# A change to a kernel

A Trainium2 kernel in raw Bass. Each change is traced through the code before it is run; then its result is given, and at the end why.

## The inputs

From the reference program:

~~~python
D_MODEL = 1024
BATCH = 1
SEQ = 2048
DEPTH = 1
D_MIX = D_MODEL
HG_HEADS = 4
HG_DK = 64
HG_DV = 64
HG_WIDTH = HG_HEADS * HG_DV
HG_CHUNK = 64
POOL_WINDOWS = (2, 4, 8, 16)
POOL_GROUPS = len(POOL_WINDOWS)
POOL_GDIM = 64
POOL_WIDTH = POOL_GROUPS * POOL_GDIM
ATT_HEADS = 8
ATT_KV_HEADS = 2
ATT_HDIM = 64
ATT_WIDTH = ATT_HEADS * ATT_HDIM
WINDOW = 128
ATT_BLOCK = WINDOW
D_FF = 2816
CONV_WIDTH = 3
EPS = 1e-6
IN_COLS = (HG_HEADS * HG_DK, HG_HEADS * HG_DK, HG_WIDTH, HG_WIDTH, POOL_WIDTH,
           ATT_WIDTH, ATT_KV_HEADS * ATT_HDIM, ATT_KV_HEADS * ATT_HDIM)
IN_SPLITS = tuple(int(s) for s in np.cumsum(IN_COLS)[:-1])
D_IN = sum(IN_COLS)
kernel_name = 'hymba_style_hybrid_block'
_drawn_inputs = setup_inputs
def setup_inputs(seed: int = 0) -> dict:
    key = jax.random.key(seed)
    ks = jax.random.split(key, 20)
    def nrm(k, shape, scale):
        return jax.random.normal(k, shape, jnp.float32) * scale
    return {
        'x': nrm(ks[0], (BATCH, SEQ, D_MODEL), 1.0),
        'c': nrm(ks[1], (BATCH, D_MODEL), 1.0),
        'w_ada': nrm(ks[2], (DEPTH, D_MODEL, 6 * D_MODEL), D_MODEL ** -0.5),
        'b_ada': nrm(ks[3], (DEPTH, 6 * D_MODEL), 0.01),
        'g_pre_mix': 1.0 + nrm(ks[4], (DEPTH, D_MODEL), 0.1),
        'g_post_mix': 1.0 + nrm(ks[5], (DEPTH, D_MODEL), 0.1),
        'w_in': nrm(ks[6], (DEPTH, D_MODEL, D_IN), D_MODEL ** -0.5),
        'hg_lb_logits': nrm(ks[7], (DEPTH, HG_HEADS * HG_DK), 1.0),
        'hg_norm': 1.0 + nrm(ks[8], (DEPTH, HG_DV), 0.1),
        'pool_w': nrm(ks[9], (DEPTH, POOL_GROUPS, POOL_GDIM, POOL_GDIM), POOL_GDIM ** -0.5),
        'pool_scale': 1.0 + nrm(ks[10], (DEPTH, POOL_WIDTH), 0.1),
        'attn_sinks': nrm(ks[11], (DEPTH, ATT_HEADS), 1.0),
        'w_out': nrm(ks[12], (DEPTH, D_MIX, D_MODEL), D_MIX ** -0.5),
        'g_pre_ffn': 1.0 + nrm(ks[13], (DEPTH, D_MODEL), 0.1),
        'g_post_ffn': 1.0 + nrm(ks[14], (DEPTH, D_MODEL), 0.1),
        'w_up': nrm(ks[15], (DEPTH, D_MODEL, 2 * D_FF), D_MODEL ** -0.5),
        'conv_w': nrm(ks[16], (DEPTH, CONV_WIDTH, 2 * D_FF), CONV_WIDTH ** -0.5),
        'conv_b': nrm(ks[17], (DEPTH, 2 * D_FF), 0.01),
        'w_down': nrm(ks[18], (DEPTH, D_FF, D_MODEL), D_FF ** -0.5),
    }
def setup_inputs(seed=0):
    import zlib
    import numpy as np
    out = dict(_drawn_inputs(seed))
    spreads = {}
    factors = {'b_ada': 3.644, 'attn_sinks': 8.0, 'conv_b': 8.0}
    for name, (base, spread) in spreads.items():
        noise = np.random.default_rng([zlib.crc32(name.encode()), seed]).standard_normal(out[name].shape)
        drawn = base * np.exp(spread * noise) if base else spread * noise
        out[name] = jnp.asarray(drawn.astype(out[name].dtype))
    for name, factor in factors.items():
        out[name] = (out[name] * factor).astype(out[name].dtype)
    return out
~~~

## The kernel

This version passes the check below. Parts that the changes do not touch are left out, as marked.

~~~python
import concourse.bass as bass
from concourse import mybir
from contextlib import ExitStack
P = 128
D = 1024
S = 2048
BT = 512
NB = S // BT
TT = BT // P
KD = D // P
DIN = 2048
FF = 2816
# ... lines 13 to 25 left out
U_IN, U_OUT = 16, 8
OFF_OUT = U_IN
OUT_K = ((4, 5), (6, 7), (0, 1), (2, 3))
NS = (2, 2, 2, 2, 3)
NF = len(NS)
LG = NF - 1
ST0 = tuple(sum(NS[:f]) for f in range(NF))
STEPS = sum(NS)
# ... lines 34 to 43 left out
DN_K = ((0, 1), (2,), (3, 4), (5,))
class Plan:
    def __init__(self, per_group):
        self.up, self.down, n = {}, {}, U_IN + U_OUT
        for f in range(NF):
            for i in range(NS[f]):
                for u in range(4):
                    self.up[f, i, u], n = n, n + 1
# ... lines 52 to 54 left out
        self.down[LG] = n
        self.units = n + 8
        self.up_of = {n: key for key, n in self.up.items()}
        self.dn_of = {self.down[f] + q: (f, q) for f in range(LG) for q in range(per_group)}
    def width(self, n):
        return 512 * len(DN_K[(n - self.down[LG]) % 4]) if n >= self.down[LG] else 1024
FIRST, REST = Plan(4), Plan(7)
assert FIRST.units % RING == 0
def row_of(n):
    if n < U_IN + U_OUT:
        return n
    if n in FIRST.up_of:
        return REST.up[FIRST.up_of[n]]
# ... lines 68 to 70 left out
    return REST.down[LG] + n - FIRST.down[LG]
def kept(n):
    return sum(row_of(m) is not None for m in range(n % RING, n + 1, RING))
def pair_of(n):
    if n in FIRST.up_of:
        f, i, u = FIRST.up_of[n]
        return (U_IN + U_OUT) // 2 + 2 * (ST0[f] + i) + u // 2, u % 2
    if n >= FIRST.down[LG]:
        v = n - FIRST.down[LG]
        return (U_IN + U_OUT) // 2 + 2 * STEPS + v // 2, v % 2
# ... lines 81 to 92 left out
def before(b):
    if not b:
        return 0, 0, 0
    return FIRST.units + (b - 1) * REST.units, Y_ADDS0 + (b - 1) * Y_ADDS, 6 * LG + (b - 1) * 7 * LG
Y_SUMS0 = (LG - 1) * 8
Y_ADDS0 = Y_SUMS0 + 8
Y_SUMS = 2 * len(ADDS) + (LG - 1) * 14
# ... lines 100 to 103 left out
        return ("y_copied", 4 * q + t + 1) if f == 0 else ("y_added", (f - 1) * 8 + 4 * q + t + 1)
    if f == 0:
        return ("y_copied", b * 8 + (2 * COPIES.index(q) + t + 1)) if q in COPIES else ("y_added", y0 + 2 * ADDS.index(q) + t + 1)
    return "y_added", y0 + (2 * len(ADDS) + (f - 1) * 14 + 2 * q + t + 1)
def final(b, t, n):
    return evac(b, LG - 1, FINAL[t // 2 * 2, n], t % 2) if b else evac(b, LG - 1, n, t)
E_IN = U_IN
EVACS = E_IN + 4 * STEPS
G_BANKS = (4, 7, 4, 7)
ADA_SETS = 6 * D // 512
ADA_PRE = 4
ADA_AFTER = {1: 4, 3: 5, 5: 6, 6: 7, 7: 8, 8: 9, 9: 10, 10: 11}
ADA_SLOT = ((0, 1), (2, 3), (4, 5), (6, 7), (0, 1), (2, 3), (8, 0), (1, 3), (8, 0), (1, 3), (7, 9), (0, 1))
ADA_BANK = 3
ADA_FIRST = (0, 2, 1, 3)
FILL_BANK = 7
FILL = {0: (13, 4, 8), 1: (14, 0, 2), 2: (14, 2, 5), 3: (14, 5, 8), 4: (15, 0, 2), 5: (15, 2, 4), 6: (15, 4, 6), 7: (15, 6, 8)}
def ada_use(e, h):
# ... lines 122 to 128 stand in the diff
    def __call__(self, ins):
        self.n += 1
        ins.then_inc(self.sem, 1)
        self.eng.wait_ge(self.sem, self.base + self.n)
def hymba_block(nc, x, c, w_ada, b_ada, g_pre_mix, g_post_mix, w_in, hg_norm, pool_w, pool_scale,
                attn_sinks, w_out, g_pre_ffn, g_post_ffn, w_up, conv_w, conv_b, w_down, out):
    fp32, f32r, bf16 = mybir.dt.float32, mybir.dt.float32r, mybir.dt.bfloat16
    i32 = mybir.dt.int32
    ALU = mybir.AluOpType
    ACT = mybir.ActivationFunctionType
    AX = mybir.AxisListType.X
    ds = bass.ds
    x_d = x.rearrange("b s d -> (b s) d")
    out_d = out.rearrange("b s d -> (b s) d")
    w_ada_d = w_ada.rearrange("l (k p) n -> p (l k) n", p=P)
    w_in_d = w_in.rearrange("l (k p) n -> p (l k) n", p=P)
    w_out_d = w_out.rearrange("l (k p) n -> p (l k) n", p=P)
    w_up_d = w_up.rearrange("l (k p) n -> p (l k) n", p=P)
# ... lines 147 to 149 left out
    with ctx:
        def sb(name, shape, dt=fp32, at=ctx):
            return at.enter_context(nc.sbuf_tensor(name, shape, dt))
        def sem(name):
            return ctx.enter_context(nc.semaphore(name))
# ... lines 155 to 239 left out
        wide.close()
        ZR = sb("ZR", [P, 2, 2 * TT, P // 2], fp32, early)
        early.close()
        late = ExitStack()
        SM = sb("SM", [P, 3, 4, WIN], fp32, late)
        PT = sb("PT", [P, 2, 2, 4, P], fp32, late)
        late.close()
        res = ExitStack()
        XR = sb("XR", [P, TT, D], fp32, res)
        res.close()
        mix.close()
        ffn = ExitStack()
        def fb(name, shape, dt=fp32):
            return sb(name, shape, dt, ffn)
        XN_ = fb("XN_place", [P, TT, D])
        pTh = fb("pTh", [P, 2, 7, 256], f32r)
        pTl = fb("pTl", [P, 2, 7, 256], f32r)
        Y = fb("Y", [P, TT, D])
# ... lines 258 to 264 stand in the diff
        sb("PV_place", [P, 2, 16 + BT], fp32, pre)
        AWQK = sb("AWQK", [P, 4, 512], fp32, pre)
        sb("B_A_place", [P, 2 * BT + TT * HH * P], fp32, pre)
        stage = sb("stage", [P, 3, P], fp32, pre)
        PW32 = sb("PW32", [P, 2, 64], fp32, pre)
        sb("VH_rest_place", [P, 512], fp32, pre)
        AWT = sb("AWT", [P, 4, 512], fp32, pre)
        pre.close()
        gk = ExitStack()
        AWG = sb("AWG", [P, 4, 512], fp32, gk)
        AWO = sb("AWO", [P, 4, 512], fp32, gk)
        gk.close()
        by512 = lambda y: y.rearrange("p (k n) -> p k n", n=512)
        AW = (by512(XT[:, 0:2, :].rearrange("p t d -> p (t d)")), by512(XT[:, 2:4, :].rearrange("p t d -> p (t d)")),
              AWA[:], AQ[:], by512(ZB[:].rearrange("p a n -> p (a n)")),
              AWZ[:], AWQK[:], AWT[:], AWG[:], AWO[:])
        DG = lambda i: AWZ[:, (i + 2) % 4, :]
        RB = lambda e: G[:, e % 4 // 2, (e % 2) * 512:(e % 2) * 512 + 512]
        ada_bank = lambda e: ADA_FIRST.index(e) if e < ADA_PRE else ADA_BANK
        ada_turn = lambda e: ADA_FIRST.index(e) if e < ADA_PRE else e
        unit_bank = lambda u, first: FILL_BANK if u >= 12 else u % ADA_BANK if first else u % RING
        ps = ctx.enter_context(nc.psum_tensor("ps", [P, 8, 512], fp32))
        names = """ada0 ada1 ada2 ada3 ada4 ada5 ada6 ada7 ada8 ada9 ada_taken ada_col ident_ready params2 mod_read ab_ready next_loaded next_sq next_r raw0 raw1 w_hi w_lo unit_done ada_mm params const_ready stage_tr stage_taken cact_ready dg_ready
          g_mm g_taken x_loaded out_stored prep_r xn_ready prep_tr t32_ready t32_hi xn_high y_read t32_split acc_taken softplus logk k_ready qk_ready
          b_ready q_softplus q_sub q_exp q_ready bexp qe_ready kdd kdexp kd_ready lev_sub lev_exp z_ready level_mm level_taken
          tok_tr tok_taken dstate_mm state_ready pool_ready pool_mm intra_mm hgo_mm hgo_taken oss_ready or_ready g_softplus g_sub g_exp o_squared o_ready hgt_tr
          k_copied att_hi att_lo p_norm p_norm_a recip vd_ready p_masked s_mm row_max probs es_ready p_tr p_copied pv_mm tile_done half_ready premul fin_r fin_done edges_ready tap_done conv_done gelu_done
# ... lines 292 to 297 stand in the diff
            width = FIRST.width(n)
            hi, lo = (flat3(w(n % RING))[:, 0:width] for w in (wh, wl))
            if n in FIRST.dn_of:
                return XN[:, FIRST.dn_of[n][1], :], hi, lo
            pair, half = pair_of(n)
            if n in FIRST.up_of or n < OFF_OUT:
                return raw[:, pair % 2, :, half * P:half * P + P], wh(n % RING), wl(n % RING)
            return flat3(raw[:, pair % 2, :, :])[:, half * 1024:half * 1024 + width], hi, lo
        def sum_place(n):
            f, q = REST.dn_of[n]
            return XN[:, SUM_AT[q], :], flat3(wh(slot_of(1, n))), flat3(wl(slot_of(1, n)))
        block = ctx.enter_context(nc.Block())
        @block.sync
        def _(sp):
            def rows(dst, p0, src, n):
                sp.dma_start(stage[p0:p0 + n, dst, :], src.rearrange("l (r q) -> (l r) q", q=P)).then_inc(s["params"], 16)
            def load(slot, src, kt):
                sp.dma_start(raw[:, slot, 0:kt, :], src).then_inc(s[f"raw{slot}"], 16)
# ... lines 316 to 374 left out
            def load_quarter(f, r):
                par, half = r % 2, r // 2
                j0 = 2 * ST0[f]
# ... lines 378 to 387 left out
            def store_out(b, last=False):
                for t in range(TT - 1 if last else TT):
                    sp.wait_ge(s["fin_done"], b * 8 + TT + t + 1)
                    sp.dma_start(out_d[ds(b * BT + t * P, P), :], XT[:, t, :]).then_inc(s["out_stored"], 16)
                for h in range(2 if last else 0):
# ... lines 393 to 395 left out
            def first_block():
# ... lines 397 to 447 left out
                def load_last(p):
                    rows_ = 2 * ST0[LG] + 3 * (p % 2)
                    pair, _ = pair_of(FIRST.down[LG] + 2 * p)
                    sp.dma_start(by512(flat3(raw[:, pair % 2, :, :])[:, 0:1536]),
                                 w_down_d[:, rows_:rows_ + 3, (p // 2) * 512:(p // 2) * 512 + 512]).then_inc(s[f"raw{pair % 2}"], 16)
                for n in range(OFF_OUT + U_OUT, FIRST.units):
                    sp.wait_ge(s["w_lo"], n + 1)
                    keep(n)
                    if n in FIRST.up_of:
                        f, i, u = FIRST.up_of[n]
                        k = 2 * (ST0[f] + i) + u // 2 + 2
                        if u % 2:
                            load_up(k) if k < 2 * STEPS else load_last(k - 2 * STEPS)
                        if 0 < f < LG and i == 0 and u == 3:
                            for r in range(4):
                                load_quarter(f, r)
                        if f == LG and i == 0 and u == 2:
                            load_next(0)
                    elif n >= FIRST.down[LG]:
                        p = (n - FIRST.down[LG]) // 2
                        if (n - FIRST.down[LG]) % 2 and p + 2 < 4:
# ... lines 469 to 477 left out
            def later_block(b, last):
# ... lines 479 to 487 left out
                for n in range(OFF_OUT + SLOTS, REST.units):
# ... lines 489 to 491 left out
                    if n in REST.up_of and b == 1:
                        f, i, u = REST.up_of[n]
                        if f < LG and i == 0 and u == 2:
# ... lines 495 to 500 left out
                    if n == REST.up[LG, 0, 2] and not last:
                        if b == 1:
                            sp.wait_ge(s["w_lo"], FIRST.units + 4 * LG)
                        load_next(b)
                for u in range(0 if last else SLOTS):
                    sp.wait_ge(s["unit_done"], ub_ + (REST.units + u - SLOTS + 1))
                    fetch(b + 1, u)
                store_out(b, last)
# ... lines 509 to 514 left out
        def _(pool):
# ... lines 516 to 568 left out
            def differ(f, turn, out_, a, c):
                for r in (a, c):
                    pool.wait_ge(s[f"dq{r}"], 16 * (LG + f + 1))
# ... lines 572 to 574 left out
            for f in range(LG):
# ... lines 576 to 584 left out
        def _(pe):
# ... lines 586 to 624 left out
            def one_block(b, first, last=False):
                plan = FIRST if first else REST
                ub_, eb_, tb = before(b)[0], b * EVACS, b * 20 + 8
                def weights(n):
                    if first:
                        pe.wait_ge(s["w_hi"], n + 1)
                        pe.wait_ge(s["w_lo"], n + 1)
                    elif b == 1 and is_sum(n):
                        f, q = REST.dn_of[n]
                        pe.wait_ge(s["w_hi"], FIRST.units + 4 * f + SUMS.index(q) + 1)
                        pe.wait_ge(s["w_lo"], FIRST.units + 4 * f + SUMS.index(q) + 1)
                    else:
                        pe.wait_ge(s[f"pair{slot_of(b, n)}"], 16 * fetched(b, n))
                def k_tile(slot, k, bank):
                    w = wh(slot)[:, k, :]
                    mm(ps[:, bank, :], w, hTh[:, k, :], start=(k == 0), stop=False)
                    mm(ps[:, bank, :], w, hTl[:, k, :], start=False, stop=False)
                    ins = mm(ps[:, bank, :], wl(slot)[:, k, :], hTh[:, k, :], start=False, stop=(k == KD - 1))
                    if k == KD - 1:
                        ins.then_inc(s["unit_done"], 1)
                def mixed(k, t):
# ... lines 646 to 656 stand in the diff
                            mm(ps[:, 4 * n + t, :], h, flat(wh, j), start=f, stop=False)
                            mm(ps[:, 4 * n + t, :], l, flat(wh, j), start=False, stop=False)
                            ins = mm(ps[:, 4 * n + t, :], h, flat(wl, j), start=False, stop=e)
                        if last and t < TT - 1:
                            ins.then_inc(s["tile_done"], 1)
                    ins.then_inc(s["unit_done"], 1)
                def k_tiles(u, k0, k1, halfway=None):
                    if k0 == 0:
                        weights(u)
                        if u > 12:
                            pe.wait_ge(s["acc_taken"], eb_ + u)
                        elif u == 12:
                            pe.wait_ge(s["level_taken"], b * 13 + 11)
                        elif first and u >= ADA_BANK:
                            pe.wait_ge(s["acc_taken"], u - ADA_BANK + 1)
                        elif not first and u >= RING:
                            pe.wait_ge(s["acc_taken"], eb_ + (u - RING + 1))
                    for k in range(k0, k1):
# ... lines 675 to 775 left out
                def tokens_v():
                    pe.wait_ge(s["acc_taken"], eb_ + 6)
                    token_major((0, 1), [two_tiles(UT, 0, g) for g in range(2)])
                def tokens_va():
                    pe.wait_ge(s["acc_taken"], eb_ + 8)
# ... lines 781 to 784 left out
                def tokens_g():
                    pe.wait_ge(s["acc_taken"], eb_ + 10)
# ... lines 787 to 809 left out
                pe.wait_ge(s["acc_taken"], eb_ + 12)
# ... lines 811 to 881 left out
                for x_ in range(8):
                    if x_ == 2:
                        pe.wait_ge(s["acc_taken"], eb_ + 14)
# ... lines 885 to 891 left out
                def out_unit(u):
# ... lines 893 to 896 left out
                    elif u < 4:
                        pe.wait_ge(s["t32_split"], tb + 2 * (i - 1))
                    product_tm(OFF_OUT + u, u // 4, OUT_K[i], 0, mixed, i == 0, i == 3,
                               None)
                def last_out_units():
                    flat = lambda w, v, j: w(slot_of(b, OFF_OUT + v)).rearrange("p k n -> p (k n)")[:, j * 512:j * 512 + 512]
                    for t in range(TT):
                        for v in (6, 7):
                            if t == 0:
                                weights(OFF_OUT + v)
                            for j, k in enumerate(OUT_K[v % 4]):
                                h, l = mixed(k, t)
                                mm(ps[:, 4 + t, :], h, flat(wh, v, j), start=False, stop=False)
                                mm(ps[:, 4 + t, :], l, flat(wh, v, j), start=False, stop=False)
                                ins = mm(ps[:, 4 + t, :], h, flat(wl, v, j), start=False, stop=(v == 7 and j == 1))
                            if t == TT - 1:
                                ins.then_inc(s["unit_done"], 1)
                            elif v == 7:
# ... lines 915 to 924 left out
                pe.wait_ge(s["acc_taken"], eb_ + E_IN)
# ... lines 926 to 941 left out
                last_out_units()
                def last_tile(k):
                    mm(ps[:, k, 3 * P:4 * P], XT[:, TT - 1, k * P:k * P + P], XN[:, TT - 1, 0:P],
                       start=True, stop=True).then_inc(s["prep_tr"], 1)
                for t in range(TT):
                    pe.wait_ge(s["xn_ready"], b * 8 + 4 + t + 1)
                    for k in range(4):
                        if t == TT - 1:
                            last_tile(k)
                        else:
                            transposed(k, k, (t,))
                    if t == 1:
                        pe.wait_ge(s["y_read"], b + 1)
                        for k in range(4, KD):
                            transposed(k, k, range(2))
                    if t == 2:
                        for k in range(4, KD):
                            transposed(k, k, (t,))
# ... lines 960 to 972 stand in the diff
                        for k in range(KD):
                            k_tile(slot_of(b, n), k, u)
                def first_two_up_units():
                    n = plan.up[0, 0, 0]
                    for k in range(KD + 1):
# ... lines 978 to 984 stand in the diff
                        if k:
                            k_tile(slot_of(b, n + 1), k - 1, 1)
                def up_tile(n, k):
                    slot = slot_of(b, n)
                    mm(ps[:, 0, :], wh(slot)[:, k, :], hTh[:, k, :], start=(k == 0), stop=False)
                    mm(ps[:, 0, :], wl(slot)[:, k, :], hTh[:, k, :], start=False, stop=False)
                    pe.wait_ge(s["t32_split"], tb + (4 + k + 1))
                    ins = mm(ps[:, 0, :], wh(slot)[:, k, :], hTl[:, k, :], start=False, stop=(k == KD - 1))
                    if k == KD - 1:
                        ins.then_inc(s["unit_done"], 1)
                def plain_half(f, half):
                    units = [FIRST.down[f] + 2 * half + par for par in range(2)]
                    for i in range(2):
                        for par, n in enumerate(units):
                            if i == 0:
                                weights(n)
                            pe.wait_ge(s["p_ready"], 2 * (ST0[f] + i) + par + 1)
                            w_hi_, w_lo_ = (flat3(w(n % RING))[:, i * 512:i * 512 + 512] for w in (wh, wl))
                            for t in range(TT):
                                if i == 0 and par == 0:
                                    if half:
                                        name, count = evac(0, f, 0, t)
                                    elif f:
                                        name, count = evac(0, f - 1, 1, t)
                                    else:
                                        name, count = "t32_ready", tb + 12
                                    pe.wait_ge(s[name], count)
                                h, l = hidden(2 * i + par, t)
                                mm(ps[:, 4 + t, :], h, w_hi_, start=(i == 0 and par == 0), stop=False)
                                mm(ps[:, 4 + t, :], l, w_hi_, start=False, stop=False)
                                ins = mm(ps[:, 4 + t, :], h, w_lo_, start=False, stop=(i == 1 and par == 1))
                                if i == 1 and par == 1 and t < TT - 1:
                                    ins.then_inc(s["dn_tile"], 1)
                            if i == 1:
                                ins.then_inc(s["unit_done"], 1)
                def down_unit(f, q):
                    n = REST.down[f] + q
                    weights(n)
                    for t in range(2):
# ... lines 1024 to 1030 stand in the diff
                        tok = slice(t * P, t * P + P)
                        bank = BANK[q] + t
                        for k in range(2):
                            pe.wait_ge(s["p_ready"], b * (2 * STEPS) + (2 * (ST0[f] + k) + (1 if LEFT[q] < 3 else 2)))
                            h, l = pTh[:, k, LEFT[q], tok], pTl[:, k, LEFT[q], tok]
                            w_hi_, w_lo_ = (flat3(w(slot_of(b, n)))[:, k * 512:k * 512 + 512] for w in (wh, wl))
                            mm(ps[:, bank, :], h, w_hi_, start=(k == 0 and q < 3), stop=False, skip_group_check=True)
                            mm(ps[:, bank, :], l, w_hi_, start=False, stop=False, skip_group_check=True)
                            ins = mm(ps[:, bank, :], h, w_lo_, start=False, stop=(k == 1), skip_group_check=True)
                        if t == 0:
                            ins.then_inc(s["dn_tile"], 1)
                    ins.then_inc(s["unit_done"], 1)
                def hidden(k, t):
# ... lines 1044 to 1049 stand in the diff
                            if u == 0:
                                pe.wait_ge(s["xn_ready"], b * 8 + 12)
                                pe.wait_ge(s["y_added"], before(b)[1] + (Y_SUMS0 if first else Y_SUMS))
                            for k in range(4) if u == 0 else (2 * (u - late) + 2, 2 * (u - late) + 3):
# ... lines 1054 to 1065 stand in the diff
                            else:
                                pe.wait_ge(s["t32_ready"], tb + 20)
# ... lines 1068 to 1074 stand in the diff
                        weights(n)
                    for t in range(TT):
                        for i, n in enumerate(units):
                            for j, k in enumerate(DN_K[2 + i]):
                                h, l = hidden(k, t)
                                w_hi_, w_lo_ = (flat3(w(slot_of(b, n)))[:, j * 512:j * 512 + 512] for w in (wh, wl))
                                mm(ps[:, 4 + t, :], h, w_hi_, start=False, stop=False)
                                mm(ps[:, 4 + t, :], l, w_hi_, start=False, stop=False)
                                ins = mm(ps[:, 4 + t, :], h, w_lo_, start=False, stop=(i == 1))
                            if t == TT - 1:
                                ins.then_inc(s["unit_done"], 1)
                            elif i == 1:
                                ins.then_inc(s["tile_done"], 1)
                first_two_up_units()
                up_units(0, 0, (2, 3))
                up_units(0, 1, range(4))
                for f in range(1, NF):
                    up_units(f, 0, (0, 1))
# ... lines 1093 to 1095 left out
                    for i in range(1, NS[f]):
# ... lines 1097 to 1103 left out
        def _(act):
            act.preload_act_table_set("natural_log_exp_and_others")
            def high(n):
                src, hi, _ = split_place(n)
                act.activation(hi, src, ACT.Copy).then_inc(s["w_hi"], 1)
# ... lines 1109 to 1118 left out
            def ada_take(e):
                act.wait_ge(s["ada_mm"], ada_turn(e) + 1)
                act.activation(RB(e), ps[:, ada_bank(e), :], ACT.Copy).then_inc(s["ada_taken"], 1)
# ... lines 1122 to 1149 left out
            def one_block(b, first, last=False):
                plan = FIRST if first else REST
                ub_, eb_, tb = before(b)[0], b * EVACS, b * 20 + 8
# ... lines 1153 to 1165 left out
                def sum_high(n):
# ... lines 1167 to 1174 left out
                    act.activation(hi, src, ACT.Copy).then_inc(s["w_hi"], 1)
                def modulation(u):
                    if first and u in ADA_AFTER:
# ... lines 1178 to 1180 left out
                        act.activation(MOD[:, 16 + 4 * i:20 + 4 * i], ps[:, ADA_BANK, 0:4], ACT.Copy).then_inc(s["mod_read"], 1)
# ... lines 1182 to 1193 left out
                def to32(q, src, scale=None, bias=None):
                    act.wait_ge(s["t32_split"], tb + (q - 1))
                    if scale is None:
                        ins = act.activation(T32[:, q % 2, :], src, ACT.Copy)
                    elif bias is None:
# ... lines 1199 to 1206 left out
                def take(e, dst):
                    act.activation(dst, ps[:, unit_bank(e, first), :], ACT.Copy).then_inc(s["acc_taken"], 1)
# ... lines 1209 to 1216 left out
                act.wait_ge(s["acc_taken"], eb_ + 2)
# ... lines 1218 to 1233 left out
                act.wait_ge(s["acc_taken"], eb_ + 4)
# ... lines 1235 to 1252 left out
                def token_tile(x_, dst):
                    act.wait_ge(s["tok_tr"], b * 7 + x_ + 1)
                    act.activation(dst, ps[:, 6 + x_ % 2, :], ACT.Copy).then_inc(s["tok_taken"], 1)
# ... lines 1256 to 1261 left out
                act.wait_ge(s["acc_taken"], eb_ + 7)
                level_exp(1)
                for kv in range(2):
                    for ph in range(2):
                        act.activation(KT[64 * ph:64 * ph + 64, kv, WIN:], F[64 * kv:64 * kv + 64, 0, :], ACT.Copy)\
# ... lines 1267 to 1294 left out
                def probs_copy(x_):
# ... lines 1296 to 1298 left out
                    act.activation(PT[:, x_ % 2, 1].rearrange("p n q -> p (n q)"), ps[:, 4, :], ACT.Copy)\
# ... lines 1300 to 1306 left out
                def att_high(x_):
                    t, hh = x_ % 4, x_ // 4
                    act.wait_ge(s["pv_mm"], b * 8 + x_ + 1)
                    act.activation(ATT[:, t, 0, 2 * hh:2 * hh + 2, :].rearrange("p j (c q) -> p j c q", c=2),
                                   ps[:, 5:7, 0:128].rearrange("p c (j q) -> p j c q", j=2), ACT.Copy)\
# ... lines 1312 to 1368 left out
                if first:
                    for i in range(4):
# ... lines 1371 to 1373 left out
                        act.activation(G[:, i // 2, (i % 2) * 512:(i % 2) * 512 + 512], ps[:, G_BANKS[i], :], ACT.Copy)\
# ... lines 1375 to 1405 left out
                    prep(1, k)
                for u in (2, 3):
                    refill(OFF_OUT + U_OUT + u)
                def up_step(f, i):
                    st_ = ST0[f] + i
                    m, jb = b * (4 * STEPS) + 4 * st_, b * (2 * STEPS) + 2 * st_
                    def take_up(u):
                        n = plan.up[f, i, u]
                        act.wait_ge(s["unit_done"], ub_ + (n + 1))
                        col = 2 * st_ + (u % 2) + NFF * (u // 2)
                        if jb + u % 2 > 1:
                            act.wait_ge(s["prod_ready"], jb - 1 + u % 2)
                        act.wait_ge(s["edges_ready"], b + 1)
                        for cols, bias in ((slice(2, BT), CW[:, 3, col:col + 1]), (slice(0, 1), EG[:, 0, col:col + 1]),
                                           (slice(1, 2), EG[:, 1, col:col + 1])):
                            ins = act.activation(cv[:, u, cols], ps[:, u, cols], ACT.Identity, scale=CW[:, 2, col:col + 1], bias=bias)
                        ins.then_inc(s["tap_done"], 1)
                        refill(n + RING)
# ... lines 1424 to 1430 stand in the diff
                        down(f - 1)
                    if f == LG and i == 1 and not last:
                        next_squares()
                    take_up(2)
                    gelu(0)
                    take_up(3)
                    gelu(1)
                    if f == LG and i == NS[LG] - 1:
                        act.preload_act_table_set("natural_log_exp_and_others")
                    flat = lambda y: y.rearrange("p a n -> p (a n)")
# ... lines 1441 to 1452 stand in the diff
                        copied = (range(TT) if q % 2 else ()) if first else range(2 if q in COPIES else 0)
                        for t in copied if f == 0 else ():
                            if t == len(copied) - 1:
                                act.wait_ge(s["unit_done"], ub_ + (n + 1))
                            else:
                                act.wait_ge(s["dn_tile"], before(b)[2] + (q // 2 * 3 + t + 1 if first else q + 1))
                            t0, half = (0, q // 2) if first else DEST[q]
                            act.activation(Y[:, t0 + t, half * 512:half * 512 + 512], ps[:, (4 if first else BANK[q]) + t, :],
                                           ACT.Copy).then_inc(s["y_copied"], 1)
                        refill(n + RING)
                        sum_high(n + SLOTS)
                def next_squares():
                    act.wait_ge(s["next_loaded"], b * 16 + 32)
                    act.wait_ge(s["t32_split"], tb + 12)
                    for t in range(TT):
                        act.wait_ge(s["next_sq"], (b + 1) * (TT + 1) + t)
                        next_square(t)
                    act.preload_act_table_set("natural_log_exp_and_others")
                    next_inv_rms((b + 1) * (TT + 1) + TT)
                    act.preload_act_table(ACT.Gelu_apprx_tanh)
                act.preload_act_table(ACT.Gelu_apprx_tanh)
                for f in range(NF):
                    for i in range(NS[f]):
                        up_step(f, i)
                for u in range(4):
                    if u:
                        refill(plan.down[LG] + u + RING)
                    for k in (range(4), (4, 5), (6, 7), ())[u] if not last else ():
                        prep(0, k)
                        if k == 1:
                            refill(plan.down[LG] + RING)
                sums_ = before(b)[1] + (Y_SUMS0 if first else Y_SUMS)
                if last:
                    for t in range(TT):
                        act.wait_ge(s["y_added"], sums_ + t + 1)
                        step(act.activation(cv[:, t, :], Y[:, t, 0:512], ACT.Square, accum_out=oh[:, 0, t:t + 1]))
                    step(act.activation(oh[:, 1, :], oh[:, 0, :], ACT.Identity, scale=1.0 / D, bias=eps[:]))
                    for t in range(TT):
                        act.wait_ge(s["y_added"], sums_ + 4 + t + 1)
                        step(act.activation(cv[:, t, :], Y[:, t, 512:], ACT.Square, accum_out=ss[:, 3, t:t + 1]))
# ... lines 1493 to 1504 left out
        def _(dve):
            V = nc.vector
            tt, ts, stt = V.tensor_tensor, V.tensor_scalar, V.scalar_tensor_tensor
            pre_ = Steps(dve, s["dve_up"])
# ... lines 1509 to 1577 left out
            def one_block(b, first, last=False):
                plan = FIRST if first else REST
                eb_, tb = b * EVACS, b * 20 + 8
# ... lines 1581 to 1598 left out
                flat = lambda y: y[:].rearrange("p a n -> p (a n)")
# ... lines 1600 to 1604 left out
                def level_sub(l):
# ... lines 1606 to 1608 left out
                    v = flat(B).rearrange("p (n w) -> p n w", w=2 * w)
                    tt(ZB[:, l % 2, :].rearrange("p (n w) -> p n w", w=2 * w), v,
                       v[:, :, w - 1:w].to_broadcast([P, BT // w, 2 * w]), ALU.subtract).then_inc(s["lev_sub"], 1)
                def level_mul(l):
                    w = LEVELS[l]
                    dve.wait_ge(s["lev_exp"], b * 12 + 2 * l + 2)
                    z, q, k = (y.rearrange("p (n w) -> p n w", w=2 * w) for y in (ZB[:, l % 2, :], flat(Q), flat(K)))
# ... lines 1616 to 1674 left out
                def window_pairs(a):
                    dve.wait_ge(s["acc_taken"], eb_ + 15 + a)
# ... lines 1677 to 1699 left out
                stt(flat(QE), flat(Q), 0.0, flat(QE), ALU.min, ALU.subtract).then_inc(s["q_sub"], 1)
                level_sub(1)
                dve.wait_ge(s["q_exp"], b + 1)
                stt(flat(Q), flat(Q), HD ** -0.5, flat(QE), ALU.mult, ALU.mult).then_inc(s["q_ready"], 1)
# ... lines 1704 to 1734 left out
                stt(flat(T2), flatGT, 0.0, flat(T2), ALU.min, ALU.subtract).then_inc(s["g_sub"], 1)
# ... lines 1736 to 1745 left out
                step(tt(flatGT, flatGT, flat(T2), ALU.mult))
# ... lines 1747 to 1751 left out
                T1o = flat(T1).rearrange("p (h n) -> p h n", n=HD)
# ... lines 1753 to 1787 left out
                def tile_done(ph, n, t):
                    if t < TT - 1:
                        dve.wait_ge(s["tile_done"], b * 12 + (6 * ph + 3 * n + t + 1))
                    else:
                        dve.wait_ge(s["unit_done"], before(b)[0] + ((plan.down[LG] if ph else OFF_OUT) + 4 * n + 4))
# ... lines 1793 to 1814 left out
                up = Steps(dve, s["dve_up"], (UP_STEPS0 + (b - 1) * UP_STEPS if b else 0) + n_pre)
                h0, h1 = halo[:, :, 0], halo[:, :, 1]
                up(tt(EG[:, 0, :], CW[:, 1, :], h1, ALU.mult))
                up(tt(EG[:, 2, :], CW[:, 0, :], h0, ALU.mult))
                up(tt(EG[:, 1, :], CW[:, 0, :], h1, ALU.mult))
                up(tt(EG[:, 0, :], EG[:, 0, :], EG[:, 2, :], ALU.add))
                up(tt(EG[:, 0, :], EG[:, 0, :], CW[:, 3, :], ALU.add))
                tt(EG[:, 1, :], EG[:, 1, :], CW[:, 3, :], ALU.add).then_inc(s["edges_ready"], 1)
                def finished(t, part):
                    dve.wait_ge(s["fin_r"], b * 2 * TT + TT + t + 1)
                    stt(XT[:, t, part], XN[:, t, part], rs[:, 3, t:t + 1], XT[:, t, part], ALU.mult, ALU.add)\
                        .then_inc(s["fin_done"], 1)
                def down(f):
# ... lines 1828 to 1839 left out
                    for q in range(7):
                        for t in range(0 if f == 0 and q in COPIES else 2):
# ... lines 1842 to 1845 left out
                            last_sum = max((g, p) for g in range(LG) for p in range(7) if DEST[p] == DEST[q] and (g, p) < (f, q))
# ... lines 1847 to 1851 left out
                def last_down():
                    sums_ = before(b)[1] + (Y_SUMS0 if first else Y_SUMS)
                    if not last:
                        for k in range(KD):
                            split(12 + k, k)
                    for n in range(2):
                        for t in range(TT):
                            tile_done(1, n, t)
                            name, count = final(b, t, n)
                            dve.wait_ge(s[name], count)
                            y = Y[:, t, n * 512:n * 512 + 512]
                            tt(y, y, ps[:, 4 * n + t, :], ALU.add).then_inc(s["y_added"], 1)
                            if last:
                                dve.wait_ge(s["y_added"], sums_ + (4 * n + t + 1))
                                step(tt(XN[:, t, n * 512:n * 512 + 512], y, G[:, 1, n * 512:n * 512 + 512], ALU.mult))
                                if n and t:
                                    finished(t - 1, slice(0, D))
                def up_step(f, i):
                    st_ = ST0[f] + i
                    m, jb = b * (4 * STEPS) + 4 * st_, b * (2 * STEPS) + 2 * st_
                    def conv(u):
                        col = 2 * st_ + (u % 2) + NFF * (u // 2)
                        tap = lambda n: CW[:, n, col:col + 1]
                        dve.wait_ge(s["tap_done"], m + (u + 1))
                        up(stt(cv[:, u, 1:], ps[:, u, 0:BT - 1], tap(1), cv[:, u, 1:], ALU.mult, ALU.add))
                        stt(cv[:, u, 2:], ps[:, u, 0:BT - 2], tap(0), cv[:, u, 2:], ALU.mult, ALU.add).then_inc(s["conv_done"], 1)
                        ts(halo[:, col, :], ps[:, u, BT - 2:], 1.0, None, ALU.mult).then_inc(s["acc_taken"], 1)
# ... lines 1879 to 1888 stand in the diff
                        up(tt(s2, s1, a11, ALU.subtract))
                        tt(s4, a12, s2, ALU.subtract).then_inc(s["sums_ready"], 1)
                    def hidden_low(part):
                        dve.wait_ge(s["ph_ready"], jb + (part + 1))
# ... lines 1893 to 1905 stand in the diff
                    if f and i == 0:
                        down(f - 1)
                    if f == LG and i == 2 and not last:
                        dve.wait_ge(s["next_r"], b + 2)
                        for t in range(TT):
                            ts(XN[:, t, :], XN[:, t, :], rs[:, 0, t:t + 1], None, ALU.mult).then_inc(s["xn_ready"], 1)
                    conv(2)
                    gated(0)
                    conv(3)
                    gated(1)
                    if f < LG and not first:
                        token_half_sums()
                    hidden_low(0)
                    hidden_low(1)
                for f in range(NF):
                    for i in range(NS[f]):
                        up_step(f, i)
                assert up.n == (UP_STEPS if b else UP_STEPS0), up.n
                last_down()
                if last:
# ... lines 1926 to 1954 left out
~~~

## The check

Each version is built for the chip and then run in the instruction-level simulator with its race detector on. The run must end, and the outputs must be finite and agree with the reference within bounds. A version can fail by a data race, a semaphore race, a deadlock, NaN or inf, wrong values, a read of memory that it has not written, or a refusal by the build. The simulator fills memory that was never written with NaN and refuses most reads of bytes that still belong to an earlier tile.

## Change 1, to the kernel above

~~~diff
--- before.py
+++ after.py
@@ -122,7 +122,7 @@
     slot = ADA_SLOT[e][h]
     return slot, sum(s == slot for p in ADA_SLOT[:e] for s in p) + 1
 ACT_STEPS, DVE_STEPS = 28, 76
-UP_STEPS0, UP_STEPS = 4 * STEPS + 5, 7 * ST0[LG] + 4 * NS[LG] + 5
+UP_STEPS0, UP_STEPS = 4 * STEPS + 5, 8 * ST0[LG] + 4 * NS[LG] + 5
 class Steps:
     def __init__(self, eng, sem, base=0):
         self.eng, self.sem, self.base, self.n = eng, sem, base, 0
@@ -258,7 +258,7 @@
         EG = fb("EG", [P, 3, 2 * NFF])
         fb("EG_rest", [P, 4 * (2 + BT) - 6 * NFF])
         cv = fb("cv", [P, 4, BT])
-        P32 = fb("P32", [P, 8, 256])
+        P32 = fb("P32", [P, 5, 256])
         ffn.close()
         pre = ExitStack()
         XN__ = sb("XN_place2", [P, TT, D], fp32, pre)
@@ -292,6 +292,7 @@
           prod_ready sums_ready ph_ready p_ready y_added y_copied dn_tile t_added dq0 dq1 dq2 dq3 act_steps dve_steps dve_up act_ada pool_steps pe_fence dve_fence
           kept0 kept1 kept2 kept3 sum0 sum1 sum2 sum3 sum4 sum5 pair0 pair1 pair2 pair3 pair4 pair5""".split()
         s = {n: sem(n) for n in names}
+        products = lambda c0, c1: ps[:, 2:4, :].rearrange("p t n -> p (t n)")[:, c0:c1]
         hidden_at = lambda y, k: y[:].rearrange("p i j n -> p (i j n)")[:, k * BT:k * BT + BT]
         flat3 = lambda y: y.rearrange("p k n -> p (k n)")
         def split_place(n):
@@ -646,11 +647,11 @@
                     if k >= 4:
                         return ATT[:, t, 0, k - 4, :], ATT[:, t, 1, k - 4, :]
                     return hTh[:, k, t * P:t * P + P], hTl[:, k, t * P:t * P + P]
-                def product_tm(u, n, ks, ph, parts, first, last, bank_free=None):
+                def product_tm(u, n, ks, ph, parts, first, last, bank_waits=None):
                     flat = lambda w, j: w(slot_of(b, u)).rearrange("p k n -> p (k n)")[:, j * 512:j * 512 + 512]
                     for t in range(TT):
-                        if bank_free:
-                            pe.wait_ge(s[bank_free[0]], bank_free[1] + t)
+                        if bank_waits:
+                            pe.wait_ge(s[bank_waits[t][0]], bank_waits[t][1])
                         for j, k in enumerate(ks):
                             h, l = parts(k, t)
                             f, e = first and j == 0, last and j == len(ks) - 1
@@ -960,13 +961,20 @@
                 pe.wait_ge(s["xn_high"], b + 1)
                 for k in range(4, KD):
                     transposed(k, k, (TT - 1,)).then_inc(s["prep_tr"], 1)
+                def bank_free(at, u):
+                    if at < 4:
+                        pe.wait_ge(s["acc_taken"], eb_ + E_IN)
+                    elif u < 2:
+                        pe.wait_ge(s["prod_ready"], b * (2 * STEPS) + at // 4 * 2 - 1 + u)
+                    else:
+                        pe.wait_ge(s["p_ready"], b * (2 * STEPS) + at // 4 * 2)
                 def up_units(f, i, us):
                     for u in us:
                         n, at = plan.up[f, i, u], 4 * (ST0[f] + i) + u
                         weights(n)
                         if f == 0:
                             pe.wait_ge(s["t32_ready"], tb + (4 + u + 1))
-                        pe.wait_ge(s["acc_taken"], eb_ + (E_IN + at - 3))
+                        bank_free(at, u)
                         if f and i == 0 and u >= 2 and not first:
                             name, count = evac(b, f - 1, 4, u - 2)
                             pe.wait_ge(s[name], count)
@@ -978,7 +986,7 @@
                         if k < 2:
                             weights(n + k)
                             pe.wait_ge(s["t32_ready"], tb + (4 + k + 1))
-                            pe.wait_ge(s["acc_taken"], eb_ + (E_IN + k - 3))
+                            bank_free(0, k)
                         if k < KD:
                             pe.wait_ge(s["t32_hi"], b * 20 + (4 + k + 1))
                             up_tile(n, k)
@@ -1024,7 +1032,7 @@
                         if q < 2 and f == 0:
                             pe.wait_ge(s["t32_ready"], tb + 12)
                         elif q == 2:
-                            pe.wait_ge(s["acc_taken"], eb_ + (E_IN + 4 * (ST0[f] + 1) + 2 + t + 1))
+                            pe.wait_ge(s["p_ready"], b * (2 * STEPS) + 2 * (ST0[f] + 2))
                         else:
                             name, count = evac(b, *((f - 1, 6), (f - 1, 1), None, (f, 0), (f, 2), (f, 3), (f, 5))[q], t)
                             pe.wait_ge(s[name], count)
@@ -1044,6 +1052,8 @@
                     return tuple(y[:].rearrange("p i j n -> p (i j n)")[:, k * BT + t * P:k * BT + t * P + P] for y in (pTh, pTl))
                 def last_down():
                     late = 1 if first else 0
+                    made = b * (2 * STEPS) + 2 * STEPS
+                    first_half = [("prod_ready", made - 1), ("prod_ready", made), ("p_ready", made), ("p_ready", made)]
                     for u in range(8):
                         i, n = u % 4, plan.down[LG] + u
                         if not last and u in (0, 1 + late, 2 + late):
@@ -1054,12 +1064,9 @@
                                 if k >= 4:
                                     pe.wait_ge(s["t32_ready"], tb + (12 + k - 3))
                                 transposed(k, 4 + k % 4, range(TT)).then_inc(s["prep_tr"], 1)
-                        free = None
                         weights(n)
                         if u < 4:
                             pe.wait_ge(s["p_ready"], b * (2 * STEPS) + (2 * ST0[LG] + DN_K[i][-1] + 1))
-                            if u == 0:
-                                free = ("acc_taken", eb_ + EVACS - 3)
                         elif u == 4:
                             if last:
                                 pe.wait_ge(s["y_added"], before(b)[1] + (Y_SUMS0 if first else Y_SUMS))
@@ -1068,7 +1075,7 @@
                         elif u == 6 and last:
                             last_down_units()
                             break
-                        product_tm(n, u // 4, DN_K[i], 1, hidden, i == 0, i == 3, free)
+                        product_tm(n, u // 4, DN_K[i], 1, hidden, i == 0, i == 3, first_half if u == 0 else None)
                 def last_down_units():
                     units = [plan.down[LG] + u for u in (6, 7)]
                     for n in units:
@@ -1424,7 +1431,8 @@
                         sum_high(n + SLOTS)
                     def gelu(u):
                         act.wait_ge(s["conv_done"], m + (u + 1))
-                        act.activation(cv[:, u, :], cv[:, u, :], ACT.Gelu_apprx_tanh).then_inc(s["gelu_done"], 1)
+                        act.wait_ge(s["acc_taken"], eb_ + (E_IN + 4 * st_ + u + 1))
+                        act.activation(ps[:, u, :], cv[:, u, :], ACT.Gelu_apprx_tanh).then_inc(s["gelu_done"], 1)
                     take_up(0)
                     take_up(1)
                     if f and i == 0:
@@ -1441,12 +1449,12 @@
                     if f == LG or first:
                         for u in range(2):
                             act.wait_ge(s["prod_ready"], jb + (u + 1))
-                            act.activation(hidden_at(pTh, 2 * i + u), flat(P32[:, 2 * u:2 * u + 2, :]), ACT.Copy).then_inc(s["ph_ready"], 1)
+                            act.activation(hidden_at(pTh, 2 * i + u), ps[:, 2 + u, :], ACT.Copy).then_inc(s["ph_ready"], 1)
                         return
                     act.wait_ge(s["prod_ready"], jb + 2)
-                    act.activation(flat(pTh[:, i, 0:3, :]), flat(P32[:, 1:4, :]), ACT.Copy).then_inc(s["ph_ready"], 1)
+                    act.activation(flat(pTh[:, i, 0:3, :]), products(256, 1024), ACT.Copy).then_inc(s["ph_ready"], 1)
                     act.wait_ge(s["sums_ready"], (b - 1) * ST0[LG] + (st_ + 1))
-                    act.activation(flat(pTh[:, i, 3:7, :]), flat(P32[:, 4:8, :]), ACT.Copy).then_inc(s["ph_ready"], 1)
+                    act.activation(flat(pTh[:, i, 3:7, :]), flat(P32[:, 0:4, :]), ACT.Copy).then_inc(s["ph_ready"], 1)
                 def down(f):
                     for q in range(4 if first else 7):
                         n = plan.down[f] + q
@@ -1879,10 +1887,15 @@
                     def gated(u):
                         dve.wait_ge(s["gelu_done"], jb + (u + 1))
                         dve.wait_ge(s["conv_done"], m + (2 + u + 1))
-                        tt(P32[:, 2 * u:2 * u + 2, :].rearrange("p a n -> p (a n)"), cv[:, u, :], cv[:, 2 + u, :], ALU.mult)\
+                        dve.wait_ge(s["acc_taken"], eb_ + (E_IN + 4 * st_ + 2 + u + 1))
+                        cut = 256 if u == 0 and f < LG and not first else 0
+                        if cut:
+                            up(tt(P32[:, 4, :], ps[:, 0, 0:256], cv[:, 2, 0:256], ALU.mult))
+                        tt(ps[:, 2 + u, cut:], ps[:, u, cut:], cv[:, 2 + u, cut:], ALU.mult)\
                             .then_inc(s["prod_ready"], 1)
                     def token_half_sums():
-                        a21, a11, a22, a12, s1, s2, s3, s4 = (P32[:, j, :] for j in range(8))
+                        a11, a22, a12 = (products(256 * j, 256 * j + 256) for j in range(1, 4))
+                        s1, s2, s3, s4, a21 = (P32[:, j, :] for j in range(5))
                         dve.wait_ge(s["prod_ready"], jb + 2)
                         up(tt(s1, a21, a22, ALU.add))
                         up(tt(s3, a11, a21, ALU.subtract))
@@ -1893,13 +1906,13 @@
                         flat_ = lambda y: y.rearrange("p a n -> p (a n)")
                         if f == LG or first:
                             k = 2 * i + part
-                            tt(hidden_at(pTl, k), flat_(P32[:, 2 * part:2 * part + 2, :]), hidden_at(pTh, k).bitcast(fp32),
+                            tt(hidden_at(pTl, k), ps[:, 2 + part, :], hidden_at(pTh, k).bitcast(fp32),
                                ALU.subtract).then_inc(s["p_ready"], 1)
                             return
                         if part:
                             dve.wait_ge(s["sums_ready"], (b - 1) * ST0[LG] + (st_ + 1))
                         of = slice(3, 7) if part else slice(0, 3)
-                        tt(flat_(pTl[:, i, of, :]), flat_(P32[:, of.start + 1:of.stop + 1, :]),
+                        tt(flat_(pTl[:, i, of, :]), (flat_(P32[:, 0:4, :]) if part else products(256, 1024)),
                            flat_(pTh[:, i, of, :].bitcast(fp32)), ALU.subtract).then_inc(s["p_ready"], 1)
                     conv(0)
                     conv(1)
~~~

### Trace

1. The hunks in order.
- H1: `UP_STEPS` goes from `7 * ST0[LG]` to `8 * ST0[LG]`; semaphore `dve_up`.
- H2: `P32` shrinks from [P,8,256] to [P,5,256].
- H3: `products(c0,c1)` views PSUM banks 2 and 3 as 1024 columns.
- H4: `product_tm` takes one (semaphore, count) per tile `t`.
- H5, H6: `bank_free(at,u)` replaces the `acc_taken` waits before up units; banks 0-3; `prod_ready`, `p_ready`.
- H7: `down_unit` q==2 waits on `p_ready`.
- H8-H10: `last_down` waits on `first_half` for banks 0-3.
- H11: `gelu(u)` writes `ps[:, u, :]`, after a new `acc_taken` wait.
- H12: ACT copies the high parts from banks 2, 3 and `P32[:, 0:4]`.
- H13: `gated(u)` writes `ps[:, 2+u]`, a21 into `P32[:, 4]`; the sums read `products`.
- H14: `hidden_low` reads banks 2, 3 or `P32[:, 0:4]`.

2. Counts (H1). NS=(2,2,2,2,3), ST0=(0,2,4,6,8), STEPS=11. The old 7 per step is 4 from `conv` plus 3 from the sums. The `cut` product adds one for f<LG in later blocks: 8*8+12+5=81, equal to the new constant. In block 0 `cut` is 0, so `UP_STEPS0`=49 holds.

3. Space (H2). `P32` shrinks by 3 KiB and is the last `fb` before `ffn.close()`, so no earlier buffer moves. The highest index used is 4.

4. Operands (H11-H14). Is any DVE instruction given two PSUM inputs? `gated`: in0 `ps[:, u]`, in1 `cv` in SBUF, fp32 output to PSUM. Sums: s1=a21(SBUF)+a22(PSUM), s3=a11(PSUM)-a21, s2=s1-a11, s4=a12-s2: one PSUM input each. `hidden_low`: PSUM with `pTh`. The Trainium skill, "PSUM — Partial Sum Buffer", allows one PSUM tensor input per VectorE instruction and 4-byte writes from ACT and DVE; both hold. `products(256, 1024)` crosses from bank 2 into bank 3 as a contiguous run. The Trainium skill, "Advanced Engine Details and Errata", states that trn2 reads several banks in one instruction.

5. Values. `products` columns 256-511 are `gated(0)` with `cut:`=256 (a11), 512-767 a22, 768-1023 a12. This is the old `P32[1:4]` order. s1..s4 move from P32[4:8] to P32[0:4], and both readers follow. Columns 0-255 of bank 2 keep the raw matmul result and are never read through `products`. Every up unit opens with `start=(k == 0)` and overwrites its bank.

6. `gelu(u)` writing bank u. Block 0, st 0: `conv(0)` ends with the halo `ts` of `ps[:, 0]`, raising `acc_taken` to 17. `gelu(0)` waits 16+0+0+1=17, and `gelu(1)` waits 18. The last step of block b (st 10) waits eb_+57 and eb_+58, within EVACS=60. ACT's own `take_up` read of that bank precedes `tap_done`, which `conv` waits on. The halo read is ordered before the write.

7. `gated(u)`. It reads bank u after `gelu_done` jb+u+1 and writes bank 2+u after `acc_taken` 19 (u=0) or 20 (u=1), the halo read of `conv(2+u)`. `conv_done` covers the second `stt`, and the `up` step covers the first. While `gated(0)` uses banks 0 and 2, ACT runs `take_up(3)` on bank 3 and `gelu(1)` on bank 1: disjoint banks. The `up` after the cut product waits for its completion before `prod_ready`.

8. `bank_free`. Step st 1 of block 0, at=4: waits `prod_ready` 1, the `gated(0)` of st 0, last reader of bank 0. at=5: 2, `gated(1)`. at=6, 7: `p_ready` 2, `hidden_low(1)` of st 0. Does that also cover `hidden_low(0)`? `p_ready` has DVE as its one producer and reaches 2 only with both. ACT's reads of banks 2, 3 precede them through `ph_ready`, and s4 precedes through `sums_ready`. At st 10, at=40..43 wait 22b+19, 22b+20, 22b+20, 22b+20. For at<4 the wait is eb_+16; the old values were eb_+13..16, and PE has already passed `pe.wait_ge(s["acc_taken"], eb_ + E_IN)`. No cycle arises: `p_ready` of step st needs units of step st and `down(f-2)` or `down(f-1)` work that PE issues before that step's later units, as with the old `acc_taken` chain.

9. H7. The old wait names `conv(2+t)` of step ST0[f]+1, so BANK[2]+t is bank 2 or 3. The new count 22b+2*(ST0[f]+2) is `hidden_low(1)` of that step: for b=1, f=0 it is 26, with jb=24. The next up units on those banks keep the `evac(b, f - 1, 4, u - 2)` wait. BANK itself is left out.

10. H8-H10. made=22b+22. Banks 0, 1 wait `prod_ready` made-1 and made (the last `gated`), banks 2, 3 wait `p_ready` made. The dropped `acc_taken` waits are implied, since `gated(u)` waits on `acc_taken` itself.

11. Block 0 and f==LG: ACT reads bank 2+u after `prod_ready` jb+u+1; `hidden_low(u)` reads it after `ph_ready` jb+u+1. ACT on bank 2 may overlap `gated(1)` on banks 1 and 3; ACT on bank 3 may overlap `hidden_low(0)` on bank 2. Do two engines share a bank? No.

12. Later blocks, f<LG. Take b=1, st 0, jb=22. ACT: `act.wait_ge(s["prod_ready"], jb + 2)`, then reads `products(256, 1024)`, banks 2 and 3. DVE: `token_half_sums` opens with `dve.wait_ge(s["prod_ready"], jb + 2)`, the same count 24, then reads a22 (bank 3), a11 (bank 2) twice, a12 (bank 3). Does anything order the two streams? The printed lines of `token_half_sums` hold only that wait and the `up` self-waits on `dve_up`. The first `ph_ready` wait comes in `hidden_low(0)`, after s4. ACT's copy waits on nothing from the sums; `sums_ready` guards only its second copy. Both engines are released by one increment and read banks 2 and 3 on all 128 partitions unordered. In the old code both read `P32` in SBUF, where two reads do no harm. The Trainium skill, "PSUM — Partial Sum Buffer", states that two engines on one bank and quadrant collide, ScalarE read against VectorE read included, whatever the columns, and that colliding reads return wrong data.

13. Remaining: P32[0:4] is rewritten by the next step's sums only after `hidden_low(1)`, whose `ph_ready` jb+2 wait covers ACT's read. Its own read is covered by `prod_ready` of the next step, behind PE's `p_ready` wait. `P32[:, 4]` readers finish under `up` waits.

14. Weighing. Counts, operands, values and PE waits close. One fault stands: the unordered ACT and DVE reads of banks 2 and 3, met at block 1, step 0 and in all eight f<LG steps of every later block, on every schedule since no semaphore links them. Block 0 should run clean. The doubt is whether the detector counts a read against a read; the check lists bank conflicts among data races, so the forecast is a data race.

Verdict before the run: it fails with a data race (chance of passing: 22 in 100).

### Result

The version failed with a data race.

~~~text
PsumBankConflict: PSUM bank conflict (core 0): Activation READ(ps) and the earlier DVE READ(ps) both use PSUM bank 3, partitions 0-31, and nothing orders them: the earlier instruction is DVE instruction #767 and engine Activation is only synchronized with DVE instructions through #766.
Prior Instruction I-19887 : DVE TensorTensor wait:S[prod_ready]>=24 out=[dt.float32@P32_set:[[1280, 128], [1, 256]]] in=[dt.float32@P32_set+1024:[[1280, 128], [1, 256]], dt.float32@ps_set+1536:[[4096, 128], [1, 256]]] op=AluOpType.add  update:S[dve_up]++1
Current Instruction I-16280 : ACT Activation wait:S[prod_ready]>=24 out=[dt.float32r@pTh_set:[[3584, 128], [1, 768]]] in=[dt.float32@ps_set+1280:[[4096, 128], [1, 768]], 0, 1, 0] func=ActivationFunctionType.Copy  update:S[ph_ready]++1
~~~

## Trying a fix

Step 12 found this fault. The message's `prod_ready` count 24 is its jb + 2 at b=1; DVE #767 is the s1 add, reading a22 at ps+1536 (bank 3), and the ACT `Copy` from ps+1280 is `products(256, 1024)`. The repair must put ACT's first copy after all four sums; `sums_ready` already marks their end.

~~~diff
--- before.py
+++ after.py
@@ -1453,6 +1453,6 @@
                         return
                     act.wait_ge(s["prod_ready"], jb + 2)
+                    act.wait_ge(s["sums_ready"], (b - 1) * ST0[LG] + (st_ + 1))
                     act.activation(flat(pTh[:, i, 0:3, :]), products(256, 1024), ACT.Copy).then_inc(s["ph_ready"], 1)
-                    act.wait_ge(s["sums_ready"], (b - 1) * ST0[LG] + (st_ + 1))
                     act.activation(flat(pTh[:, i, 3:7, :]), flat(P32[:, 0:4, :]), ACT.Copy).then_inc(s["ph_ready"], 1)
                 def down(f):
~~~

The s4 increment follows the completed `up` steps, so `sums_ready` orders every PSUM read of the sums before ACT's copy. DVE next touches banks 2 and 3 in `hidden_low(0)`, after `ph_ready` jb + 1, while ACT's second copy reads only `P32`. The sums wait on nothing from this copy, so no cycle forms, and no count or space changes. A conflict in left-out lines, hidden until now, is the remaining risk. Chance of passing: 88 in 100.

The patched version passed the check.

The run confirms that no conflict or race is left in the simulator; the patched version was not run on a chip, and no hunk was tested alone. It cures the fault. The cause's "must put ACT's first copy after all four sums" is too strong: either order would do, and a wait for `ph_ready` jb + 1 before s1 is another place. Given up is the overlap of that copy with the sums.

## Why change 1 failed

The deciding rule is that of the page named in step 12: two engines may not touch one bank and quadrant at once, read against read included. Before the change the two streams were as unordered, but both read `P32` in SBUF, where two reads are harmless. By that page a chip would raise `PSUM_COLLISION` and return wrong data when the reads overlap (not run).

The trace in hindsight. Step 12 decided it, naming both streams, the shared count and the banks. The result settles step 14's doubt: the detector counts a read against a read. Step 14 is false in one clause, "the check lists bank conflicts among data races": the check as printed names data races and no bank conflicts, and only the result shows that such a conflict is reported as one. Step 9 inferred BANK[2] from the old wait, BANK being left out. The trace named no second fault, and the patched version, with one wait moved ahead of the copy, passed.

To carry over. When a buffer read by both ScalarE and VectorE moves from SBUF into PSUM, list every pair of accesses by the two engines that share a bank and quadrant, reads against reads and disjoint columns included, and check that semaphore waits order one after the other; two waits on the same producer count do not order them.
